# A change to a kernel

A Trainium2 kernel in raw Bass for eight cores. Each change is traced through the code before it is run; then its result is given, and at the end why.

## The inputs

From the reference program:

~~~python
D_MODEL = 1024
BATCH = 1
SEQ = 1024
DEPTH = 2
DEC_BATCH = 8
DEC_SEQ = 4
PAST_LEN = 512
PAGE_SIZE = 128
N_A_LAYERS = DEPTH // 2
N_B_LAYERS = DEPTH - N_A_LAYERS
SSM_GROUP = 16
SSM_GROUPS = D_MODEL // SSM_GROUP
SSM_STATE = 64
DT_MIN = 0.001
DT_MAX = 0.1
N_HEADS = 8
HEAD_DIM = D_MODEL // (2 * N_HEADS)
V_DIM = 2 * HEAD_DIM
Q_DIM = N_HEADS * 2 * HEAD_DIM
KV_DIM = Q_DIM + N_HEADS * V_DIM
D_FF = 4 * D_MODEL
NUM_BUCKETS = 32
MAX_DISTANCE = 128
Q_BLOCK = 128
N_MOD = 6
ALPHA = (2.0 * DEPTH) ** 0.25
BETA = (8.0 * DEPTH) ** -0.25
LN_EPS = 1e-5
NEG_INF = -1e30
kernel_name = "yoco_s5_diffattn_decoder_step"
~~~

The reference program's inputs, by name, type and shape, before any split over the cores:

~~~text
x_prompt: float32 [1, 1024, 1024]
x_sample: float32 [8, 4, 1024]
state_ssm_re: float32 [1, 8, 64, 64]
state_ssm_im: float32 [1, 8, 64, 64]
cache_k: float32 [40, 128, 8, 2, 64]
cache_v: float32 [40, 128, 8, 128]
page_table: int32 [8, 4]
c_prompt: float32 [1, 1024]
c_sample: float32 [8, 1024]
rel_bias: float32 [32, 8]
w_ada: float32 [2, 1024, 6144]
b_ada: float32 [2, 6144]
ln_g: float32 [2, 2, 1024]
ln_b: float32 [2, 2, 1024]
ssm_lam_re: float32 [1, 64, 64]
ssm_lam_im: float32 [1, 64, 64]
ssm_log_dt: float32 [1, 64]
ssm_b_re: float32 [1, 64, 64, 16]
ssm_b_im: float32 [1, 64, 64, 16]
ssm_c_re: float32 [1, 64, 16, 64]
ssm_c_im: float32 [1, 64, 16, 64]
ssm_d: float32 [1, 1024]
ssm_w_glu_a: float32 [1, 1024, 1024]
ssm_w_glu_b: float32 [1, 1024, 1024]
w_ada_kv: float32 [1024, 2048]
b_ada_kv: float32 [2048]
w_kv: float32 [1024, 2048]
attn_w_q: float32 [1, 1024, 1024]
attn_lam: float32 [1, 4, 64]
attn_subln_g: float32 [1, 128]
attn_w_o: float32 [1, 1024, 1024]
mlp_w1: float32 [2, 1024, 4096]
mlp_w2: float32 [2, 4096, 1024]
~~~

## The kernel

This version passes the check below. Parts that the changes do not touch are left out, as marked.

~~~python
import math
from contextlib import ExitStack, contextmanager
import numpy as np
# ... lines 4 to 10 stand in the diff
P = 128
D = 1024
KT = D // P
SEQ = 1024
NCORES = 8
NB, ST = 1, 4
NS = 8
NT = SEQ + NS
OWN = SEQ // NCORES
OT = OWN + NS
NCH = 3
CH = NT // NCH
LASTP = SEQ - 2 * CH
NC2 = 1 + NB
G, GC, NP = 64, 16, 64
GB = P // GC
L = 8
NCK = SEQ // L
H, HD, VD = 8, 64, 128
DFF = 4096
PAGE = 128
# ... lines 32 to 37 stand in the diff
NEG = -1e30
LAM_INIT = 0.8 - 0.6 * math.exp(-0.3)
NMOD = 14
WC = 256
# ... lines 42 to 48 left out
NPT = EIS + 1
class Chain:
    def __init__(self, eng, sem):
        self.eng, self.sem, self.n, self.base = eng, sem, 0, 0
# ... lines 53 to 56 left out
    def turn(self, i, per_turn, before=0):
# ... lines 58 to 92 left out
def params_block(nc, a, m):
    MAG = 12582912.0
    with ExitStack() as c:
        sb = lambda n, s, d=F32: c.enter_context(nc.sbuf_tensor(n, s, d, side="right"))
# ... lines 97 to 101 left out
        rows = sb("prows", [G, NPT, P])
# ... lines 103 to 112 left out
        signal = c.enter_context(semaphores(nc))
        S = lambda n: signal(n)
# ... lines 115 to 136 left out
        for half, (x, y) in enumerate((("ssm_c_re", "ssm_c_im"), ("ssm_c_im", "ssm_c_re"))):
# ... lines 138 to 141 left out
        for half, (x, y) in enumerate((("state_ssm_re", "state_ssm_im"), ("state_ssm_im", "state_ssm_re"))):
# ... lines 143 to 407 left out
    layer, first = divmod(2 * D + n * WC, 6 * D)
    w = a["w_ada"][layer] if layer < 2 else a["w_ada_kv"]
    return w.rearrange("(k p) n -> p k n", p=P)[:, :, first:first + WC]
def ssm_block(nc, a, m):
    with ExitStack() as c:
        sb = lambda n, s, d=F32: c.enter_context(nc.sbuf_tensor(n, s, d, side="right"))
        signal = c.enter_context(semaphores(nc))
        S = lambda n: signal(n)
# ... lines 416 to 424 left out
        low, tz = sb("low", [2 * GC + NC2, GB * (2 * L - 1) * GC]), sb("tz", [P, GB, P])
# ... lines 426 to 432 left out
        before = sb("before", [P, GB, NCK + 1])
# ... lines 434 to 436 left out
        x_in, xs_in, tz_in = S("s_x_in"), S("s_xs_in"), S("s_tz_in")
# ... lines 438 to 450 stand in the diff
        def turns(engine, turn):
# ... lines 452 to 454 left out
        def _(sp):
# ... lines 456 to 493 left out
        def _(pool):
# ... lines 495 to 516 left out
        def _(act):
# ... lines 518 to 529 left out
            def turn(i, s, last):
# ... lines 531 to 545 left out
                act.activation(gys.rearrange("b t (g h) -> b g t h", h=GC),
                               m.ps[0:NB, 2, :].rearrange("b (g t h) -> b g t h", h=GC, t=ST),
# ... lines 548 to 557 stand in the diff
                act.wait_ge(arow_out[n], 16 * (ADA_SLOTS // 4))
        @blk.tensor
        def _(pe):
            pe.sem_inc(g_turned, 1)
# ... lines 562 to 572 left out
            def turn(i, s, last):
# ... lines 574 to 589 left out
                pe.wait_ge(u_out, i + 1)
                for g in range(GB):
                    q = pe.matmul(m.ps[0:GC, 2 + g // 4, (g % 4) * P:(g % 4 + 1) * P], bcur[:, g, :], v1[:, g, 0:L, :],
# ... lines 593 to 599 stand in the diff
                pe.wait_ge(kb_ready, i + 1)
# ... lines 601 to 618 left out
                pe.wait_ge(xs_out, i + 2)
                for t in range(L):
                    pe.transpose(bank(0, t), gy[:, t, :], m.ident[:])
                for t in range(ST):
# ... lines 623 to 629 stand in the diff
            q.then_inc(st_done, 1)
        @blk.vector
        def _(v):
# ... lines 633 to 639 stand in the diff
                v1, h0cur, h0xcur = v1s[:, s], h0s[:, s], h0xs[:, s]
                gsl = bass.ds(i * GB, GB)
# ... lines 642 to 655 left out
            def turn(i, s, last):
# ... lines 657 to 666 left out
                halves = slice(0, NP), slice(NP, P)
# ... lines 668 to 689 left out
                tt(ss[:, :, gsl].rearrange("p b g -> p g b"), t1,
                   m.ps[:, 6, 0:GB * NB].rearrange("p (g b) -> p g b", b=NB), ALU.add).then_inc(xs_out, 1)
# ... lines 692 to 705 stand in the diff
            assert ch.n == PER - first, ch.n
            v.wait_ge(st_done, 1)
            v.tensor_copy(sout[0], m.ps[0:G, 0, 0:P]).then_inc(st_copied, 1)
            v.wait_ge(st_done, 2)
# ... lines 710 to 749 stand in the diff
    w = LASTP if n == NCH - 1 else CH
    gp, gs = (m.modt[:, tile + gate * KT, b:b + 1] for b in range(NC2))
    xt = m.x[:, tile, :]
    if n == NCH - 1:
        ch(v.tensor_tensor(tmp, src[:, w:CH], gs.to_broadcast([P, NS]), ALU.mult))
        ch(v.tensor_tensor(xt[:, SEQ:NT], xt[:, SEQ:NT], tmp, ALU.add))
# ... lines 756 to 770 stand in the diff
        pe.wait_ge(summed, count)
        if i >= 1:
            pe.wait_ge(self.centred, i)
        pe.matmul(m.ps[:, 6, 0:CH], m.ones[:], m.xsum[:, chunk(i)], start=True, stop=True).then_inc(self.mean_done, 1)
    def centre(self, v, m, i):
        v.wait_ge(self.mean_done, i + 1)
        mean = m.ps[:, 6, 0:CH].rearrange("p (o t) -> p o t", o=1).to_broadcast([P, KT, CH])
        v.tensor_tensor(m.x[:, :, chunk(i)], m.x[:, :, chunk(i)], mean, ALU.subtract).then_inc(self.centred, 1)
    def square(self, act, m, i):
        act.wait_ge(self.centred, i + 1)
        act.activation(self.work(m, i), m.x[:, :, chunk(i)], ACT.Square).then_inc(self.squared, 1)
    def variance(self, pe, m, i):
# ... lines 783 to 785 left out
        work = self.work(m, i)
# ... lines 787 to 789 left out
    def deviation(self, act, m, i):
        act.wait_ge(self.var_done, i + 1)
        act.activation(m.xsum[:, chunk(i)], m.ps[:, 7, 0:CH], ACT.Sqrt, bias=m.eps[:]).then_inc(self.std_ready, 1)
    def scale(self, v, ch, m, i):
        v.wait_ge(self.std_ready, i + 1)
        ch(v.reciprocal(m.xsum[:, chunk(i)], m.xsum[:, chunk(i)]))
        rstd = m.xsum[:, chunk(i)].rearrange("p (o t) -> p o t", o=1).to_broadcast([P, KT, CH])
        v.tensor_tensor(m.x[:, :, chunk(i)], m.x[:, :, chunk(i)], rstd, ALU.mult).then_inc(self.scaled, 1)
# ... lines 798 to 830 stand in the diff
    bat = m.bat[:, 2 * KT:NMOD * KT].rearrange("p (t o) -> p t o", o=1).to_broadcast([P, LATE, NC2])
# ... lines 832 to 837 left out
    tt, ts = v.tensor_tensor, v.tensor_scalar
# ... lines 839 to 850 left out
def modulate(v, ch, m, dst, n, tiles=slice(0, KT)):
    parts = ((0, slice(0, OWN)), (1, slice(OWN, TW)))
    wide = lambda x, b, w: x[:, n, tiles, b:b + 1].to_broadcast([P, tiles.stop - tiles.start, w])
    for b, cols in parts:
        q = v.tensor_tensor(dst[:, tiles, cols], m.xo[:, tiles, cols], wide(m.cs, b, cols.stop - cols.start), ALU.mult)
    ch(q)
    for b, cols in parts:
        q = v.tensor_tensor(dst[:, tiles, cols], dst[:, tiles, cols], wide(m.cb, b, cols.stop - cols.start), ALU.add)
    return q
def first_layer_block(nc, a, m, st):
    with ExitStack() as c:
        signal = c.enter_context(semaphores(nc))
# ... lines 863 to 876 stand in the diff
        xrows = m.kt[:].rearrange("p h t -> p (h t)")[:, 0:SEQ // P * D].rearrange("p (t f) -> p t f", f=D)
        tiles = [(m.xsum[0:ST, 0:D], a["x_sample"].rearrange("b t f -> (b t) f"), SEQ, ST)]
# ... lines 879 to 881 left out
        row_bank = lambda t: 2 + 2 * (t % 3) if t < BEFORE else 6
# ... lines 883 to 890 stand in the diff
        ups = [[(f, n) for f in range(HK) for n in range(NCH)] for _ in range(TURNS)]
        ups[0] = [(f, n) for n in range(NCH) for f in range(HK)]
        downs = [[(t, n) for t in range(KT) for n in range(NCH)] for _ in range(TURNS)]
# ... lines 894 to 910 stand in the diff
        cols = lambda w: w.rearrange("(k p) n -> p k n", p=P)
        w1, w2, wk, wq = cols(a["mlp_w1"][0]), cols(a["mlp_w2"][0]), cols(a["w_kv"]), cols(a["attn_w_q"][0])
        def pieces(n):
            if n < W1:
                return glu_halves(a, st, n)
            if n < KV0:
                e, j = divmod(n - W1, 4)
                if j < 2:
                    parts, src = KT, w1[:, :, e * HK * P + j * WC:e * HK * P + (j + 1) * WC]
                else:
                    parts, src = HK, w2[:, e * HK:(e + 1) * HK, (j - 2) * 512:(j - 1) * 512]
            else:
# ... lines 923 to 929 stand in the diff
            for t, (dst, src, _, _) in enumerate(tiles):
                sp.dma_start(dst, src).then_inc(row_in[t], 16)
                if t == 3:
# ... lines 933 to 956 stand in the diff
            sp.dma_start(a["o_v_sample"].rearrange("b t h e -> (b t) (h e)"), m.v[row:row + ST, TT - 1, :]).then_inc(m.stored, 16)
            sp.dma_start(a["o_v_prompt"][0].rearrange("p h e -> p (h e)"), m.v[:, TT - 2, :]).then_inc(m.stored, 16)
            sp.wait_ge(values_in, 16)
            sp.wait_ge(m.stored, 64 + 32 + 32)
        @blk.gpsimd
        def _(pool):
            def add_up(order, g, x_in, count, summed):
# ... lines 964 to 967 left out
                else:
                    pool.wait_ge(summed, order.index((t - 1, n)) + 1)
                    pool.tensor_tensor(m.xsum[:, chunk(n)], m.xsum[:, chunk(n)], m.x[:, t, chunk(n)], ALU.add).then_inc(summed, 1)
            def add_glu(first, last):
                for p in range(first, last):
                    add_up(pairs, p, x_done, p + 1, glu_sums)
# ... lines 974 to 1014 stand in the diff
                act.wait_ge(pair_done, p + 1)
                if p >= 2:
                    act.wait_ge(pair_out, p - 1)
                act.activation(sig[:, p % 2], m.ps[:, 2 * (p % 3) + 1, 0:CH], ACT.Sigmoid).then_inc(sig_ready, 1)
            def squares(e, first, last):
# ... lines 1020 to 1083 stand in the diff
            def gate(p):
                t, n = pairs[p]
                v.wait_ge(sig_ready, p + 1)
                v.tensor_tensor(prod[:, p % 2], m.ps[:, 2 * (p % 3), 0:CH], sig[:, p % 2], ALU.mult).then_inc(pair_out, 1)
                v.wait_ge(pair_out, p + 1)
                gated_add(v, ch, m, prod[:, p % 2], 2, t, n, x_done, tmp[:])
# ... lines 1090 to 1098 stand in the diff
                    t, n = downs[e][g]
                    v.wait_ge(down_done, e * DOWN + g + 1)
                    gated_add(v, ch, m, m.ps[:, g % 6, 0:CH], 5, t, n, bank_free, tmp[:])
            def keep(first, last):
                for g in range(first, last):
                    n, what, t, ck = groups[g]
# ... lines 1105 to 1113 left out
                    elif what == "v":
                        if s == 0 and t == TT - 1:
                            v.wait_ge(m.stored, 64 + 32)
                        q = v.tensor_copy(m.v[:, t, s * WC:(s + 1) * WC], m.ps[:, g % 6, 0:WC])
                    else:
# ... lines 1119 to 1125 stand in the diff
            v.sem_inc(mods_read, 1)
            for n in range(NCH):
                v.wait_ge(rows_copied, tiles_for[n])
                if n == NCH - 1:
                    v.wait_ge(pads, 1)
# ... lines 1131 to 1152 stand in the diff
            v.wait_ge(gained, 1)
            add(0, 0, DOWN)
# ... lines 1155 to 1159 left out
            norm1.centre(v, m, 0)
            add(LAST, 10, 14)
# ... lines 1162 to 1176 stand in the diff
            ch(v.tensor_tensor(m.xo[:], m.xo[:], coef(32), ALU.add))
            modulate(v, ch, m, m.oh, 3).then_inc(modulated, 1)
# ... lines 1179 to 1196 stand in the diff
                for j in range(2):
                    glu_half(p, j)
            def bank(e, g):
                if e * TURN + g >= 6:
                    pe.wait_ge(bank_free, e * TURN + g - 5)
                else:
                    pe.wait_ge(pair_out, len(pairs) - 2 + g // 2)
                return m.ps[:, g % 6, 0:CH]
# ... lines 1205 to 1230 stand in the diff
                    q = pe.transpose(m.ps[0:n, 6 + h // 4, (h % 4) * P:(h % 4 + 1) * P], m.kt[:, h, first:first + n], m.ident[:])
                q.then_inc(turned, 1)
            def project(first, last):
                for g in range(first, last):
                    n, what, t, ck = groups[g]
                    if g == first_q:
                        pe.wait_ge(kv_free, end[KS - 1])
                        turn_keys(P, SEQ - P)
# ... lines 1239 to 1250 stand in the diff
                        pe.wait_ge(kv_free, g - 5)
                    else:
                        pe.wait_ge(bank_free, TURNS * TURN + g - 5)
# ... lines 1254 to 1265 stand in the diff
            def turn_row(t):
                src, _, _, n = tiles[t]
# ... lines 1268 to 1284 left out
            for t in range(BEFORE, len(tiles)):
                turn_row(t)
# ... lines 1287 to 1301 stand in the diff
            norm0.variance(pe, m, 2)
            up(0, 4, UP)
# ... lines 1304 to 1322 left out
def backwards(x):
    step, n = x.ap[-1]
    return bass.AP(x.tensor, x.offset + (n - 1) * step, [*x.ap[:-1], [-step, n]])
def attention_block(nc, a, m):
    with ExitStack() as c:
        sb = lambda n, s, d=F32: c.enter_context(nc.sbuf_tensor("t_" + n, s, d, side="right"))
        signal = c.enter_context(semaphores(nc))
        S = lambda n: signal("t_" + n)
        KB = SEQ // P
        HS = H * ST
        R, RH = P, P // H
# ... lines 1334 to 1361 left out
        ck = a["cache_k"].rearrange("n p h c d -> (n p) (h c d)")
# ... lines 1363 to 1601 left out
def layer_block(nc, a, m):
    with ExitStack() as c:
        sb = lambda n, s, d=F32: c.enter_context(nc.sbuf_tensor("e_" + n, s, d, side="right"))
        signal = c.enter_context(semaphores(nc))
        S = lambda n: signal("e_" + n)
        raw = sb("raw", [P, RING, KT * WC])
        FT = DFF // P
        TPS = WC // P
        hid, relu = sb("hid", [P, FT, TW]), sb("relu", [P, 2, TPS, TW])
        work, sums, std, gain = sb("work", [P, KT, TW]), sb("sums", [P, KT, TW]), sb("std", [P, 2, TW]), sb("gain", [P, 1])
        rows, srows = sb("rows", [P, D]), sb("srows", [ST, D])
        landed = [S(f"landed{i}") for i in range(RING)]
        used, squared, summed, deviated, ready = S("used"), S("squared"), S("summed"), S("deviated"), S("ready")
        added, relu_ready, hid_ready, y_ready, chain = S("added"), S("relu"), S("hid"), S("y"), S("dve")
        half_done, turned, copied, heads_set, inverse, spread = (
            S("half_done"), S("turned"), S("copied"), S("heads_set"), S("inverse"), S("spread"))
# ... lines 1618 to 1786 left out
def program(nc, a):
    with ExitStack() as c:
        sb = lambda n, s, d=F32: c.enter_context(nc.sbuf_tensor(n, s, d))
        m = Mem()
        m.stored = c.enter_context(nc.semaphore("outputs_stored"))
        m.ps = c.enter_context(nc.psum_tensor("ps", [P, 8, 512], F32))
# ... lines 1793 to 1798 left out
        with ExitStack() as held, ExitStack() as keys:
            with ExitStack() as ch:
                with ExitStack() as c1:
# ... lines 1802 to 1809 left out
                    m.spread = sb1("spread", [P, 2, G])
# ... lines 1811 to 1817 stand in the diff
                m.xo, m.oh = sbh(held, "xo", [P, KT, OT]), sbh(held, "oh", [P, KT, OT])
                m.pair = sbh(held, "pair", [P, 4, CH])
                m.q = m.pair[:].rearrange("p n t -> p (n t)")[:, 0:H * OT].rearrange("p (h t) -> p h t", t=OT)
                xv = sbh(keys, "xv", [P, (KT + 1) * NT])
# ... lines 1822 to 1828 stand in the diff
                first_layer_block(nc, a, m, st)
# ... lines 1830 to 1853 left out
    own.update(c_valid=valid, c_keymask=keymask)
    return {name + "_in": np.ascontiguousarray(x) for name, x in own.items()}
def kernel(**inputs):
# ... lines 1857 to 1873 left out
    for name, _ in _OUTS:
        parts = [x["out_" + name] for x in r]
# ... lines 1876 to 1880 left out
~~~

## The check

Each version is built for the chip and then run in the instruction-level simulator with its race detector on. The run must end, and the outputs must be finite and agree with the reference within bounds. A version can fail by a data race, a semaphore race, a deadlock, NaN or inf, wrong values, a read of memory that it has not written, or a refusal by the build. The simulator fills memory that was never written with NaN and refuses most reads of bytes that still belong to an earlier tile.

## Change 1, to the kernel above

~~~diff
--- before.py
+++ after.py
@@ -4,7 +4,6 @@
 import concourse.bass as bass
 from concourse import mybir
 F32 = mybir.dt.float32
-F32R = mybir.dt.float32r
 I32 = mybir.dt.int32
 ALU = mybir.AluOpType
 ACT = mybir.ActivationFunctionType
@@ -32,6 +31,7 @@
 PAST = 512
 NPG = PAST // PAGE
 RING = 12
+SLOTS1 = 8
 TW = OWN + ST
 ALPHA = (2.0 * 2) ** 0.25
 LN_EPS = 1e-5
@@ -438,13 +438,13 @@
         y_done = S("s_y_done")
         u_turned, w_turned, k_done, xx_done, g_turned, st_done = (
             S("s_u_turned"), S("s_w_turned"), S("s_k_done"), S("s_xx_done"), S("s_g_turned"), S("s_st_done"))
-        u_out, w_out, gelu_out, g_hi = S("s_u_out"), S("s_w_out"), S("s_gelu"), S("s_g_hi")
-        gen, kb_ready, pq_ready, xs_out, g_lo, st_copied = (S("s_gen"), S("s_kb"), S("s_pq"), S("s_xs_out"), S("s_g_lo"), S("s_st_cp"))
+        u_out, w_out, gelu_out, h_out = S("s_u_out"), S("s_w_out"), S("s_gelu"), S("s_h_out")
+        gen, kb_ready, pq_ready, xs_out, st_copied = (S("s_gen"), S("s_kb"), S("s_pq"), S("s_xs_out"), S("s_st_cp"))
         rot_ready, rot_used, zero_ready = S("s_rot"), S("s_rot_used"), S("s_zero")
         dve_chain, pool_chain = S("s_dve"), S("s_pool")
         zeros = [(u[:, :, NCK:NU], 0.0), (kb, 0.0), (before[:, :, 0:1], 0.0),
                  (es[:, :, 0:1], 0.0), (ec[:, :, 0:1], 1.0),
-                 (m.hhi[:, :, SEQ + ST:NT].bitcast(F32), 0.0), (m.hlo[:, :, SEQ + ST:NT].bitcast(F32), 0.0)]
+                 (m.h[:, :, SEQ + ST:NT], 0.0)]
         blk = c.enter_context(nc.Block())
         UNITS = ADA_PER // 2
         row_bank = lambda unit: 3 if unit % UNITS == 1 else 7
@@ -548,10 +548,10 @@
                                ACT.Gelu_apprx_tanh).then_inc(gelu_out, 1)
                 keep_row(units[2])
                 act.wait_ge(g_turned, i + 2)
-                act.copy(m.hhi[:, bass.ds(i, 1), 0:SEQ].rearrange("p o (c t) -> p (o t) c", t=L),
+                act.copy(m.h[:, bass.ds(i, 1), 0:SEQ].rearrange("p o (c t) -> p (o t) c", t=L),
                          m.ps[:, 0:2, :].rearrange("p u (t c) -> p (u t) c", c=NCK))
-                act.copy(m.hhi[:, bass.ds(i, 1), SEQ:SEQ + ST].rearrange("p o (b t) -> p (o t) b", t=ST),
-                         m.ps[:, 6, 0:ST].rearrange("p (t b) -> p t b", b=NB)).then_inc(g_hi, 1)
+                act.copy(m.h[:, bass.ds(i, 1), SEQ:SEQ + ST].rearrange("p o (b t) -> p (o t) b", t=ST),
+                         m.ps[:, 6, 0:ST].rearrange("p (t b) -> p t b", b=NB)).then_inc(h_out, 1)
             regroup(0)
             turns(act, turn)
             for n in range(2):
@@ -593,7 +593,8 @@
                                   start=True, stop=True)
                 q.then_inc(k_done, 1)
                 pe.wait_ge(w_out, i + 1)
-                pe.wait_ge(g_lo, i + 1)
+                if i >= 1:
+                    pe.wait_ge(h_out, i)
                 for g in range(GB):
                     pe.matmul(bank(0, g), w[:, g, :], u[:, g, 0:NCK], start=True, stop=True)
                 pe.wait_ge(xs_out, i + 1)
@@ -623,7 +624,7 @@
                     q = pe.transpose(m.ps[:, 6, t * NB:(t + 1) * NB], gys[:, t, :], m.ident[0:NB, 0:NB])
                 q.then_inc(g_turned, 1)
             turns(pe, turn)
-            pe.wait_ge(g_lo, KT + 1)
+            pe.wait_ge(h_out, KT)
             pe.transpose(m.ps[0:G, 0, 0:P], last_state[:], m.ident[:]).then_inc(st_done, 1)
             for b in range(NB):
                 q = pe.transpose(m.ps[0:G, 1 + b // 4, (b % 4) * P:(b % 4 + 1) * P], ss[:, b, :], m.ident[:])
@@ -633,7 +634,6 @@
             ch = Chain(v, dve_chain)
             tt = v.tensor_tensor
             v.sem_inc(rot_used, 1)
-            v.sem_inc(g_lo, 1)
             v.sem_inc(xs_out, 1)
             v.wait_ge(zero_ready, len(zeros))
             def generate(i, s):
@@ -692,14 +692,6 @@
                 v.wait_ge(xs_out, i + 2)
                 if not last:
                     generate(i + 1, 1 - s)
-                v.wait_ge(g_hi, i + 1)
-                for dst, src in (
-                    (lambda x: x[:, bass.ds(i, 1), 0:SEQ].rearrange("p o (c t) -> p (o t) c", t=L),
-                     m.ps[:, 0:2, :].rearrange("p u (t c) -> p (u t) c", c=NCK)),
-                    (lambda x: x[:, bass.ds(i, 1), SEQ:SEQ + ST].rearrange("p o (b t) -> p (o t) b", t=ST),
-                     m.ps[:, 6, 0:ST].rearrange("p (t b) -> p t b", b=NB))):
-                    q = tt(dst(m.hlo), src, dst(m.hhi).bitcast(F32), ALU.subtract)
-                q.then_inc(g_lo, 1)
             generate(0, 0)
             first, PER = ch.n, 12
             turns(v, turn)
@@ -710,40 +702,20 @@
             v.tensor_copy(sout[1], m.ps[0:G, 1, 0:P]).then_inc(st_copied, 1)
 class Stream:
     def __init__(self, nc, c, name):
-        sb = lambda n, d=F32: c.enter_context(nc.sbuf_tensor(f"{name}_{n}", [P, 2, KT * WC], d))
-        self.raw, self.hi, self.lo = sb("wraw"), sb("whi", F32R), sb("wlo", F32R)
+        self.raw = c.enter_context(nc.sbuf_tensor(f"{name}_wraw", [P, SLOTS1, KT * WC], F32))
         signal = c.enter_context(semaphores(nc))
-        self.landed = [signal(f"{name}_landed0"), signal(f"{name}_landed1")]
-        self.hi_ready, self.lo_ready = signal(f"{name}_hi_ready"), signal(f"{name}_lo_ready")
+        self.landed = [signal(f"{name}_landed{n}") for n in range(SLOTS1)]
     def load(self, sp, n, pieces, free=None, count=None):
-        if n >= 2:
-            sp.wait_ge(free or self.lo_ready, count or n - 1)
+        if n >= SLOTS1:
+            sp.wait_ge(free, count)
         for dst, src in pieces:
-            sp.dma_start(dst, src).then_inc(self.landed[n % 2], 16)
+            sp.dma_start(dst, src).then_inc(self.landed[n % SLOTS1], 16)
     def landed_by(self, n):
-        glu = min(n, KT - 2 + n % 2)
-        return 32 * (glu // 2 + 1) + 16 * (n // 2 - glu // 2)
-    def cut_hi(self, act, n, done=None, count=None, slot=None):
-        slot = n if slot is None else slot
-        act.wait_ge(self.landed[slot % 2], self.landed_by(slot))
-        if done is not None:
-            act.wait_ge(done, count)
-        act.copy(self.hi[:, n % 2], self.raw[:, slot % 2]).then_inc(self.hi_ready, 1)
-    def cut_lo(self, pool, n, slot=None):
-        slot = n if slot is None else slot
-        pool.wait_ge(self.hi_ready, n + 1)
-        pool.tensor_tensor(self.lo[:, n % 2], self.raw[:, slot % 2], self.hi[:, n % 2].bitcast(F32),
-                           ALU.subtract).then_inc(self.lo_ready, 1)
-    def wait_landed(self, pe, slot):
-        pe.wait_ge(self.landed[slot % 2], self.landed_by(slot))
-    def wait_cut(self, pe, n):
-        pe.wait_ge(self.lo_ready, n + 1)
+        return sum(32 if i < KT else 16 for i in range(n % SLOTS1, n + 1, SLOTS1))
+    def wait_landed(self, pe, n):
+        pe.wait_ge(self.landed[n % SLOTS1], self.landed_by(n))
     def parts(self, n, k):
-        return tuple(x[:, n % 2].rearrange("p (k n) -> p k n", k=k) for x in (self.hi, self.lo))
-def three_pass(pe, out, lhs, rhs, first, last):
-    pe.matmul(out, lhs[0], rhs[0], start=first, stop=False)
-    pe.matmul(out, lhs[1], rhs[0], start=False, stop=False)
-    return pe.matmul(out, lhs[0], rhs[1], start=False, stop=last)
+        return self.raw[:, n % SLOTS1].rearrange("p (k n) -> p k n", k=k)
 def chunk(n):
     return slice(n * CH, (n + 1) * CH)
 def gated_add(v, ch, m, src, gate, tile, n, free, tmp):
@@ -756,15 +728,15 @@
     v.scalar_tensor_tensor(xt[:, n * CH:n * CH + w], src[:, 0:w], gp, xt[:, n * CH:n * CH + w],
                            ALU.mult, ALU.add).then_inc(free, 1)
 def glu_halves(a, st, t):
-    view = st.raw[:, t % 2].rearrange("p (h k n) -> p h k n", h=2, n=P)
+    view = st.raw[:, t % SLOTS1].rearrange("p (h k n) -> p h k n", h=2, n=P)
     return [(view[:, h], w[0].rearrange("(k p) n -> p k n", p=P)[:, :, t * P:(t + 1) * P])
             for h, w in enumerate((a["ssm_w_glu_a"], a["ssm_w_glu_b"]))]
 class Norm:
-    def __init__(self, S, name, n, pool_tiles):
-        self.n, self.pool_tiles = n, pool_tiles
+    def __init__(self, S, name, n):
+        self.n = n
         (self.mean_done, self.centred, self.squared, self.var_done, self.std_ready, self.scaled, self.samples_ready,
-         self.h_ready, self.hi_ready, self.pool_low, self.dve_low) = (S(f"{name}_{step}") for step in (
-             "mean", "centred", "squared", "var", "std", "scaled", "samples", "h", "hi", "pool_low", "dve_low"))
+         self.h_ready) = (S(f"{name}_{step}") for step in (
+             "mean", "centred", "squared", "var", "std", "scaled", "samples", "h"))
     def work(self, m, i):
         return m.kt[:, :, chunk(i)]
     def mean(self, pe, m, i, summed, count):
@@ -798,33 +770,20 @@
         if i == NCH - 1:
             v.wait_ge(self.scaled, NCH)
             coef = lambda x: x[:, self.n, :, 1:NC2].to_broadcast([P, KT, NS])
-            dst = self.work(m, i)[:, :, LASTP:CH]
+            dst = m.h[:, :, SEQ:NT]
             ch(v.tensor_tensor(dst, m.x[:, :, SEQ:NT], coef(m.cs), ALU.mult))
             v.tensor_tensor(dst, dst, coef(m.cb), ALU.add).then_inc(self.samples_ready, 1)
     def modulate(self, act, m, i):
         act.wait_ge(self.scaled, i + 1)
         width = LASTP if i == NCH - 1 else CH
-        work = self.work(m, i)
         for k in range(KT):
-            q = act.activation(work[:, k, 0:width], m.x[:, k, i * CH:i * CH + width], ACT.Identity,
+            q = act.activation(m.h[:, k, i * CH:i * CH + width], m.x[:, k, i * CH:i * CH + width], ACT.Identity,
                                scale=m.cs[:, self.n, k, 0:1], bias=m.cb[:, self.n, k, 0:1])
         q.then_inc(self.h_ready, 1)
-        act.wait_ge(self.h_ready, i + 1)
+    def wait_input(self, pe, i):
+        pe.wait_ge(self.h_ready, i + 1)
         if i == NCH - 1:
-            act.wait_ge(self.samples_ready, 1)
-        act.copy(m.hhi[:, :, chunk(i)], work).then_inc(self.hi_ready, 1)
-    def low(self, engine, m, i, tiles, done):
-        engine.wait_ge(self.hi_ready, i + 1)
-        engine.tensor_tensor(m.hlo[:, tiles, chunk(i)], self.work(m, i)[:, tiles], m.hhi[:, tiles, chunk(i)].bitcast(F32),
-                             ALU.subtract).then_inc(done, 1)
-    def low_pool(self, pool, m, i):
-        self.low(pool, m, i, slice(0, self.pool_tiles), self.pool_low)
-    def low_dve(self, v, m, i):
-        self.low(v, m, i, slice(self.pool_tiles, KT), self.dve_low)
-    def wait_input(self, pe, i):
-        if self.pool_tiles:
-            pe.wait_ge(self.pool_low, i + 1)
-        pe.wait_ge(self.dve_low, i + 1)
+            pe.wait_ge(self.samples_ready, 1)
 def modulations(v, ch, m):
     tt, ts = v.tensor_tensor, v.tensor_scalar
     LATE = (NMOD - 2) * KT
@@ -863,14 +822,14 @@
         S = lambda n: signal("f_" + n)
         tmp = c.enter_context(nc.sbuf_tensor("f_tmp", [P, NS], F32, side="right"))
         sig, prod = m.pair[:, 0:2], m.pair[:, 2:4]
-        relu, sq = m.pair[:, 0:2], m.pair[:, 2:4]
+        relu, RELU = m.pair, 4
         pair_done, sig_ready, pair_out, x_done, glu_sums = S("pair"), S("sig"), S("pair_out"), S("x_done"), S("glu_sums")
-        up_done, down_done, relu_ready, bank_free, hid_hi, hid_lo, mlp_sums, gained = (
-            S("up"), S("down"), S("relu"), S("free"), S("hid_hi"), S("hid_lo"), S("mlp_sums"), S("gained"))
+        up_done, down_done, relu_ready, bank_free, mlp_sums, gained = (
+            S("up"), S("down"), S("relu"), S("free"), S("mlp_sums"), S("gained"))
         done, kv_free, half_added, values_in = S("done"), S("kv_free"), S("half"), S("values_in")
         turned, copied = S("turned"), S("copied")
         modulated, chain = S("modulated"), S("dve")
-        norm0, norm1 = Norm(S, "n0", 0, 3), Norm(S, "n1", 1, 0)
+        norm0, norm1 = Norm(S, "n0", 0), Norm(S, "n1", 1)
         rows_turned, rows_copied, pads, arows_in, arows_turned, mods_read = (
             S("rows_turned"), S("rows_copied"), S("pads"), S("arows_in"), S("arows_turned"), S("mods_read"))
         LATE = (NMOD - 2) * KT
@@ -883,8 +842,9 @@
         tiles_for = [1 + -(-min(SEQ, (n + 1) * CH) // P) for n in range(NCH)]
         arows = m.tail[0:LATE, 0:NC2 * P].rearrange("r (b f) -> r b f", b=NC2)
         blk = c.enter_context(nc.Block())
-        pairs = [(t, n) for t in range(KT - 2) for n in range(NCH)]
-        pairs += [(t, n) for n in range(NCH) for t in range(KT - 2, KT)]
+        pairs = [(t, n) for t in range(KT - 4) for n in range(NCH)]
+        pairs += [(t, n) for n in range(NCH) for t in range(KT - 4, KT)]
+        ready_at = [pairs.index((KT - 1, n)) + 1 for n in range(NCH)]
         glu_end = [max(p for p, (t, _) in enumerate(pairs) if t == tile) + 1 for tile in range(KT)]
         HK, TURNS, UP, DOWN = 4, DFF // (4 * P), 4 * NCH, KT * NCH
         TURN = UP + DOWN
@@ -894,17 +854,14 @@
         downs[-1] = [(t, n) for n in range(NCH) for t in range(KT)]
         W1, LAST = KT, TURNS - 1
         KV0 = W1 + 4 * TURNS
-        khi, klo = m.kk[:, 0], m.kk[:, 1]
         up_end = lambda e, half: max(g for g, (f, _) in enumerate(ups[e]) if f // 2 == half) + 1
-        last_a = max(g for g, (t, _) in enumerate(downs[-1]) if t < KT // 2) + 1
+        down_end = lambda e, half: max(g for g, (t, _) in enumerate(downs[e]) if t // (KT // 2) == half) + 1
         TT, KS, QS, TPS = SEQ // P + 1, D // WC, D // WC, WC // P
         order = [("k", s) for s in range(KS)] + [(what, s) for s in range(KS) for what in ("q", "v")]
         SLOTS = len(order)
         place = {x: n for n, x in enumerate(order)}
-        cut_of = {n: KV0 + sum(what != "q" for what, _ in order[:n]) for n, (what, _) in enumerate(order) if what != "q"}
-        groups = [(n, "k", t, ck) for ck in range(NCH) for n in range(2) for t in range(TPS)]
-        groups += [(n, what, t, ck) for n, (what, _) in enumerate(order) if n >= 2
-                   for ck in range(NCH if what == "k" else 1) for t in range(TT if what == "v" else TPS)]
+        groups = [(n, "k", t, ck) for ck in range(NCH) for n in range(KS) for t in range(TPS)]
+        groups += [(n, what, t, 0) for n, (what, _) in enumerate(order) if n >= KS for t in range(TT if what == "v" else TPS)]
         end = [max(g for g, x in enumerate(groups) if x[0] == n) + 1 for n in range(SLOTS)]
         first_q = groups.index((place["q", 0], "q", 0, 0))
         rows = m.v[:, TT - 1, :]
@@ -923,7 +880,16 @@
                 what, s = order[n - KV0]
                 s += KS * (what == "v")
                 parts, src = KT, (wq if what == "q" else wk)[:, :, s * WC:(s + 1) * WC]
-            return [(st.raw[:, n % 2].rearrange("p (k n) -> p k n", k=parts), src)]
+            return [(st.parts(n, parts), src)]
+        def freed(n):
+            if n < W1:
+                return pair_done, glu_end[n]
+            if n < KV0:
+                e, j = divmod(n - W1, 4)
+                if j < 2:
+                    return up_done, e * UP + up_end(e, j)
+                return down_done, e * DOWN + down_end(e, j - 2)
+            return done, end[n - KV0]
         @blk.sync
         def _(sp):
             st.load(sp, 0, pieces(0))
@@ -933,24 +899,11 @@
                     for b in range(NC2):
                         sp.dma_start(arows[:, b, :], a["s_mod"][b].rearrange("(r f) -> r f", f=P)).then_inc(arows_in, 16)
                     st.load(sp, 1, pieces(1))
-            def load_projection(n):
-                before = n - 2
-                if before < 0:
-                    st.load(sp, KV0 + n, pieces(KV0 + n))
-                elif order[before][0] == "q":
-                    st.load(sp, KV0 + n, pieces(KV0 + n), done, end[before])
+            for n in range(2, KV0 + SLOTS):
+                if n < SLOTS1:
+                    st.load(sp, n, pieces(n))
                 else:
-                    st.load(sp, KV0 + n, pieces(KV0 + n), st.lo_ready, cut_of[before] + 1)
-            for n in range(2, KV0):
-                st.load(sp, n, pieces(n))
-            for n in range(place["v", 0] + 2):
-                load_projection(n)
-            sp.wait_ge(copied, 1)
-            sp.dma_start(a["o_k_prompt"][0].rearrange("p h c d -> p (h c d)"), rows).then_inc(m.stored, 16)
-            sp.wait_ge(copied, 2)
-            sp.dma_start(a["o_k_sample"].rearrange("b t h c d -> (b t) (h c d)"), m.tail[32:32 + ST]).then_inc(m.stored, 16)
-            for n in range(place["v", 0] + 2, SLOTS):
-                load_projection(n)
+                    st.load(sp, n, pieces(n), *freed(n - SLOTS1))
             sp.wait_ge(kv_free, end[SLOTS - 1])
             row = P - NS
             sp.dma_start(m.vn, m.v[row:row + ST, TT - 1, :]).then_inc(values_in, 16)
@@ -974,41 +927,9 @@
             def add_mlp(first, last):
                 for g in range(first, last):
                     add_up(downs[-1], g, bank_free, LAST * TURN + UP + g + 1, mlp_sums)
-            def hidden_low(e, first, last):
-                for g in range(first, last):
-                    f, n = ups[e][g]
-                    pool.wait_ge(hid_hi, e * UP + g + 1)
-                    pool.tensor_tensor(klo[:, f, chunk(n)], sq[:, g % 2], khi[:, f, chunk(n)].bitcast(F32),
-                                       ALU.subtract).then_inc(hid_lo, 1)
             pool.memset(m.x[:, :, SEQ + ST:NT], 0.0).then_inc(pads, 1)
-            st.cut_lo(pool, 1)
-            for t in range(KT - 2):
-                add_glu(t * NCH, (t + 1) * NCH)
-                st.cut_lo(pool, t + 2)
-            add_glu(18, 22)
-            norm0.low_pool(pool, m, 0)
-            st.cut_lo(pool, W1)
-            add_glu(22, 24)
-            st.cut_lo(pool, W1 + 1)
-            norm0.low_pool(pool, m, 1)
-            hidden_low(0, 0, 4)
-            norm0.low_pool(pool, m, 2)
-            for e in range(TURNS):
-                if e > 0:
-                    st.cut_lo(pool, W1 + 4 * e + 1)
-                half = up_end(e, 0)
-                hidden_low(e, 4 if e == 0 else 0, half)
-                st.cut_lo(pool, W1 + 4 * e + 2)
-                hidden_low(e, half, UP)
-                st.cut_lo(pool, W1 + 4 * e + 3)
-                if e < LAST:
-                    st.cut_lo(pool, W1 + 4 * e + 4)
-            add_mlp(0, last_a)
-            st.cut_lo(pool, KV0)
-            add_mlp(last_a, DOWN)
-            for n in range(1, SLOTS):
-                if n in cut_of:
-                    st.cut_lo(pool, cut_of[n], KV0 + n)
+            add_glu(0, len(pairs))
+            add_mlp(0, DOWN)
         @blk.scalar
         def _(act):
             def sigmoid(p):
@@ -1020,64 +941,46 @@
                 for g in range(first, last):
                     f, n = ups[e][g]
                     act.wait_ge(up_done, e * UP + g + 1)
-                    act.activation(relu[:, g % 2], m.ps[:, g % 6, 0:CH], ACT.Relu).then_inc(relu_ready, 1)
-                    act.wait_ge(bank_free, e * TURN + g + 1)
-                    act.copy(khi[:, f, chunk(n)], sq[:, g % 2]).then_inc(hid_hi, 1)
+                    if g >= RELU:
+                        act.wait_ge(bank_free, e * TURN + g - RELU + 1)
+                    act.activation(relu[:, g % RELU], m.ps[:, g % 6, 0:CH], ACT.Relu).then_inc(relu_ready, 1)
             def keep_rows(first, last):
                 for t in range(first, last):
                     _, _, start, n = tiles[t]
                     act.wait_ge(rows_turned, t + 1)
                     act.mul(m.x[:, :, start:start + n], m.ps[:, row_bank(t):row_bank(t) + 2, :].rearrange("p u (k q) -> p (u k) q", q=P)[:, :, 0:n],
                             ALPHA).then_inc(rows_copied, 1)
-            keep_rows(0, 2)
-            st.cut_hi(act, 0)
-            keep_rows(2, 5)
-            st.cut_hi(act, 1)
-            keep_rows(5, len(tiles))
-            for p in range(21):
+            keep_rows(0, len(tiles))
+            for p in range(ready_at[0] + 1):
                 sigmoid(p)
-                if p + 1 in glu_end:
-                    st.cut_hi(act, pairs[p][0] + 2, pair_done, p + 1)
             norm0.square(act, m, 0)
-            sigmoid(21)
+            sigmoid(ready_at[0] + 1)
             norm0.deviation(act, m, 0)
             norm0.modulate(act, m, 0)
-            st.cut_hi(act, W1, pair_done, glu_end[KT - 2])
-            sigmoid(22)
+            for p in range(ready_at[0] + 2, ready_at[1] + 1):
+                sigmoid(p)
             norm0.square(act, m, 1)
-            sigmoid(23)
-            st.cut_hi(act, W1 + 1, pair_done, glu_end[KT - 1])
+            sigmoid(ready_at[1] + 1)
             norm0.deviation(act, m, 1)
             norm0.modulate(act, m, 1)
+            for p in range(ready_at[1] + 2, len(pairs)):
+                sigmoid(p)
+            squares(0, 0, 1)
             norm0.square(act, m, 2)
-            squares(0, 0, 4)
+            squares(0, 1, 3)
             norm0.deviation(act, m, 2)
             norm0.modulate(act, m, 2)
-            for e in range(TURNS):
-                if e > 0:
-                    st.cut_hi(act, W1 + 4 * e + 1, down_done, e * DOWN)
-                half = up_end(e, 0)
-                squares(e, 4 if e == 0 else 0, half)
-                st.cut_hi(act, W1 + 4 * e + 2, up_done, e * UP + half)
-                squares(e, half, UP)
-                st.cut_hi(act, W1 + 4 * e + 3, up_done, (e + 1) * UP)
-                if e < LAST:
-                    st.cut_hi(act, W1 + 4 * e + 4, down_done, e * DOWN + DOWN // 2)
-            norm1.square(act, m, 0)
-            norm1.deviation(act, m, 0)
-            norm1.modulate(act, m, 0)
-            norm1.square(act, m, 1)
-            st.cut_hi(act, KV0, down_done, LAST * DOWN + last_a)
-            norm1.deviation(act, m, 1)
-            st.cut_hi(act, KV0 + 1, down_done, TURNS * DOWN)
-            norm1.modulate(act, m, 1)
-            norm1.square(act, m, 2)
-            norm1.deviation(act, m, 2)
-            norm1.modulate(act, m, 2)
-            held_by = {cut_of[n]: end[n] for n in cut_of}
-            for n in range(2, SLOTS):
-                if n in cut_of:
-                    st.cut_hi(act, cut_of[n], done, held_by[cut_of[n] - 2], KV0 + n)
+            squares(0, 3, UP)
+            for e in range(1, TURNS):
+                squares(e, 0, UP)
+            for n in range(NCH):
+                norm1.square(act, m, n)
+                norm1.deviation(act, m, n)
+                norm1.modulate(act, m, n)
+            act.wait_ge(copied, 1)
+            act.dma_start(a["o_k_prompt"][0].rearrange("p h c d -> p (h c d)"), rows).then_inc(m.stored, 16)
+            act.wait_ge(copied, 2)
+            act.dma_start(a["o_k_sample"].rearrange("b t h c d -> (b t) (h c d)"), m.tail[32:32 + ST]).then_inc(m.stored, 16)
         @blk.vector
         def _(v):
             ch = Chain(v, chain)
@@ -1090,9 +993,8 @@
             def hidden(e, first, last):
                 for g in range(first, last):
                     v.wait_ge(relu_ready, e * UP + g + 1)
-                    if e * UP + g >= 2:
-                        v.wait_ge(hid_lo, e * UP + g - 1)
-                    v.scalar_tensor_tensor(sq[:, g % 2], m.ps[:, g % 6, 0:CH], 0.0, relu[:, g % 2], ALU.max,
+                    f, n = ups[e][g]
+                    v.scalar_tensor_tensor(m.kk[:, f, chunk(n)], m.ps[:, g % 6, 0:CH], 0.0, relu[:, g % RELU], ALU.max,
                                            ALU.mult).then_inc(bank_free, 1)
             def add(e, first, last):
                 for g in range(first, last):
@@ -1119,7 +1021,6 @@
                         v.tensor_copy(m.q[:, s * TPS + t, OWN:TW], m.ps[:, g % 6, OWN:TW])
                         q = v.tensor_copy(backwards(m.q[:, s * TPS + t, 0:OWN]), m.ps[:, g % 6, 0:OWN])
                     q.then_inc(kv_free, 1)
-            st.cut_lo(v, 0)
             v.wait_ge(arows_turned, 1)
             v.wait_ge(m.stored, 64)
             modulations(v, ch, m)
@@ -1131,22 +1032,23 @@
                 gate(n)
                 if n == 0:
                     coefficients(v, ch, m)
-            for p in range(NCH, 21):
+            for p in range(NCH, ready_at[0] + 1):
                 gate(p)
             norm0.centre(v, m, 0)
-            gate(21)
+            gate(ready_at[0] + 1)
             norm0.scale(v, ch, m, 0)
+            for p in range(ready_at[0] + 2, ready_at[1] + 1):
+                gate(p)
             norm0.centre(v, m, 1)
-            norm0.low_dve(v, m, 0)
-            gate(22)
-            gate(23)
+            gate(ready_at[1] + 1)
             norm0.scale(v, ch, m, 1)
+            for p in range(ready_at[1] + 2, len(pairs)):
+                gate(p)
+            hidden(0, 0, 1)
             norm0.centre(v, m, 2)
-            norm0.low_dve(v, m, 1)
-            hidden(0, 0, 4)
+            hidden(0, 1, 3)
             norm0.scale(v, ch, m, 2)
-            norm0.low_dve(v, m, 2)
-            hidden(0, 4, UP)
+            hidden(0, 3, UP)
             for k in range(KT):
                 q = v.tensor_scalar(m.x[:, k, :], m.x[:, k, :], m.lna[:, k:k + 1], m.lna[:, 32 + k:32 + k + 1], ALU.mult, ALU.add)
             q.then_inc(gained, 1)
@@ -1162,15 +1064,12 @@
             norm1.scale(v, ch, m, 0)
             add(LAST, 14, 18)
             norm1.centre(v, m, 1)
-            norm1.low_dve(v, m, 0)
             add(LAST, 18, 22)
             norm1.scale(v, ch, m, 1)
             add(LAST, 22, DOWN)
             norm1.centre(v, m, 2)
-            norm1.low_dve(v, m, 1)
             keep(0, 4)
             norm1.scale(v, ch, m, 2)
-            norm1.low_dve(v, m, 2)
             ch(v.tensor_copy(m.xo[:], m.x[:, :, NT - OT:NT]))
             coef = lambda o: m.lna[:, o + KT:o + 2 * KT].rearrange("p (k o) -> p k o", o=1).to_broadcast([P, KT, OT])
             ch(v.tensor_tensor(m.xo[:], m.xo[:], coef(0), ALU.mult))
@@ -1179,18 +1078,16 @@
             keep(4, len(groups))
         @blk.tensor
         def _(pe):
-            halves = lambda x: [x[:, h * KT * P:(h + 1) * KT * P].rearrange("p (k n) -> p k n", n=P) for h in range(2)]
             def glu_half(p, j):
                 t, n = pairs[p]
-                st.wait_cut(pe, t)
+                st.wait_landed(pe, t)
                 if p >= 3:
                     pe.wait_ge(pair_out, p - 2)
                 elif p >= 1:
                     pe.wait_ge(rows_copied, BEFORE)
-                hi, lo = halves(st.hi[:, t % 2]), halves(st.lo[:, t % 2])
+                w = st.parts(t, 2 * KT)[:, j * KT:(j + 1) * KT]
                 for k in range(KT):
-                    q = three_pass(pe, m.ps[:, 2 * (p % 3) + j, 0:CH], (hi[j][:, k], lo[j][:, k]),
-                                   [x[:, k, chunk(n)] for x in (m.hhi, m.hlo)], k == 0, k == KT - 1)
+                    q = pe.matmul(m.ps[:, 2 * (p % 3) + j, 0:CH], w[:, k], m.h[:, k, chunk(n)], start=(k == 0), stop=(k == KT - 1))
                 if j == 1:
                     q.then_inc(pair_done, 1)
             def glu(p):
@@ -1205,26 +1102,26 @@
             def up(e, first, last):
                 for g in range(first, last):
                     f, n = ups[e][g]
-                    st.wait_cut(pe, W1 + 4 * e + f // 2)
+                    st.wait_landed(pe, W1 + 4 * e + f // 2)
                     if e == 0 and f == 0:
                         norm0.wait_input(pe, n)
                     w = st.parts(W1 + 4 * e + f // 2, KT)
                     out = bank(e, g)
                     for k in range(KT):
-                        q = three_pass(pe, out, [x[:, k, (f % 2) * P:(f % 2 + 1) * P] for x in w],
-                                       [x[:, k, chunk(n)] for x in (m.hhi, m.hlo)], k == 0, k == KT - 1)
+                        q = pe.matmul(out, w[:, k, (f % 2) * P:(f % 2 + 1) * P], m.h[:, k, chunk(n)],
+                                      start=(k == 0), stop=(k == KT - 1))
                     q.then_inc(up_done, 1)
             def down(e, first, last):
                 for g in range(first, last):
                     t, n = downs[e][g]
-                    st.wait_cut(pe, W1 + 4 * e + 2 + t // 4)
+                    st.wait_landed(pe, W1 + 4 * e + 2 + t // 4)
                     w = st.parts(W1 + 4 * e + 2 + t // 4, HK)
                     out = bank(e, UP + g)
                     for k in range(HK):
                         if t == 0:
-                            pe.wait_ge(hid_lo, e * UP + ups[e].index((k, n)) + 1)
-                        q = three_pass(pe, out, [x[:, k, (t % 4) * P:(t % 4 + 1) * P] for x in w],
-                                       [x[:, k, chunk(n)] for x in (khi, klo)], k == 0, k == HK - 1)
+                            pe.wait_ge(bank_free, e * TURN + ups[e].index((k, n)) + 1)
+                        q = pe.matmul(out, w[:, k, (t % 4) * P:(t % 4 + 1) * P], m.kk[:, k, chunk(n)],
+                                      start=(k == 0), stop=(k == HK - 1))
                     q.then_inc(down_done, 1)
             def turn_keys(n, first):
                 for h in range(H):
@@ -1239,12 +1136,8 @@
                         pe.wait_ge(copied, 1)
                         turn_keys(ST, SEQ)
                         pe.wait_ge(modulated, 1)
-                    if what == "q":
-                        st.wait_landed(pe, KV0 + n)
-                        w = st.raw[:, (KV0 + n) % 2].rearrange("p (k n) -> p k n", k=KT)
-                    else:
-                        st.wait_cut(pe, cut_of[n])
-                        w = st.parts(cut_of[n], KT)
+                    st.wait_landed(pe, KV0 + n)
+                    w = st.parts(KV0 + n, KT)
                     if what == "k" and n == 0 and t == 0:
                         norm1.wait_input(pe, ck)
                     if g >= 6:
@@ -1254,12 +1147,11 @@
                     start = t * P if t < TT - 1 else NT - P
                     cols_ = slice(t * P, (t + 1) * P)
                     for k in range(KT):
-                        x = (m.hhi, m.hlo)
                         ends = k == 0, k == KT - 1
                         if what == "k":
-                            q = three_pass(pe, m.ps[:, g % 6, 0:CH], [y[:, k, cols_] for y in w], [y[:, k, chunk(ck)] for y in x], *ends)
+                            q = pe.matmul(m.ps[:, g % 6, 0:CH], w[:, k, cols_], m.h[:, k, chunk(ck)], start=ends[0], stop=ends[1])
                         elif what == "v":
-                            q = three_pass(pe, m.ps[:, g % 6, 0:WC], [y[:, k, start:start + P] for y in x], [y[:, k, :] for y in w], *ends)
+                            q = pe.matmul(m.ps[:, g % 6, 0:WC], m.h[:, k, start:start + P], w[:, k, :], start=ends[0], stop=ends[1])
                         else:
                             q = pe.matmul(m.ps[:, g % 6, 0:TW], w[:, k, cols_], m.oh[:, k, 0:TW], start=ends[0], stop=ends[1])
                     q.then_inc(done, 1)
@@ -1287,15 +1179,20 @@
                 p, j = divmod(t - BEFORE + 2, 2)
                 glu_half(p, j)
             glu_half(3, 1)
-            for p in range(4, 21):
+            for p in range(4, ready_at[0] + 1):
                 glu(p)
-            norm0.mean(pe, m, 0, glu_sums, pairs.index((KT - 1, 0)) + 1)
-            glu(21)
+            norm0.mean(pe, m, 0, glu_sums, ready_at[0])
+            for p in range(ready_at[0] + 1, ready_at[0] + 3):
+                glu(p)
             norm0.variance(pe, m, 0)
-            glu(22)
-            norm0.mean(pe, m, 1, glu_sums, pairs.index((KT - 1, 1)) + 1)
-            glu(23)
+            for p in range(ready_at[0] + 3, ready_at[1] + 1):
+                glu(p)
+            norm0.mean(pe, m, 1, glu_sums, ready_at[1])
+            for p in range(ready_at[1] + 1, ready_at[1] + 3):
+                glu(p)
             norm0.variance(pe, m, 1)
+            for p in range(ready_at[1] + 3, len(pairs)):
+                glu(p)
             up(0, 0, 1)
             norm0.mean(pe, m, 2, glu_sums, len(pairs))
             up(0, 1, 4)
@@ -1811,7 +1708,7 @@
                     with nc.sbuf_tensor("arows", [NC2, 2, D], F32, side="right") as m.arows:
                         with nc.sbuf_tensor("wada", [P, 2 * NSL, KT, WC], F32, side="right") as m.wada:
                             params_block(nc, a, m)
-                    m.hhi, m.hlo = (ch.enter_context(nc.sbuf_tensor(n, [P, KT, NT], F32R)) for n in ("hhi", "hlo"))
+                    m.h = ch.enter_context(nc.sbuf_tensor("h", [P, KT, NT], F32))
                     ssm_block(nc, a, m)
                 st = Stream(nc, ch, "first")
                 sbh = lambda stack, n, s, d=F32: stack.enter_context(nc.sbuf_tensor(n, s, d, side="right"))
@@ -1822,7 +1719,7 @@
                 m.x = xv[:, 0:KT * NT].rearrange("p (k t) -> p k t", t=NT)
                 m.xsum = xv[:, KT * NT:(KT + 1) * NT]
                 m.v = xv[:, 0:(SEQ // P + 1) * D].rearrange("p (t f) -> p t f", f=D)
-                m.kk = sbh(keys, "kk", [P, 2, H // 2, NT], F32R)
+                m.kk = sbh(keys, "kk", [P, H // 2, NT])
                 m.kt = nc.alloc_sbuf_tensor_at("kt", [P, H, NT], F32, offset=nc.sbuf_top)
                 m.tail = sbh(keys, "tail", [P, D])
                 m.vn = m.tail[0:ST]
~~~

### Trace

1. The diff, in order.
 - Constants: `F32R` goes, `SLOTS1 = 8` comes.
 - `ssm_block`: `m.hhi`/`m.hlo` become `m.h`; `g_hi`/`g_lo` become `h_out`; DVE loses its subtraction; one entry of `zeros` goes.
 - `Stream`: raw ring of 8 slots, 8 `landed` semaphores, no cuts, plain fp32 matmuls.
 - `Norm`: `modulate` and the sample part write `m.h` directly; `wait_input` uses `h_ready` and `samples_ready`.
 - First layer: `relu` is all of `m.pair` (4 slots), `sq` is gone; new `pairs` order, `ready_at`, `down_end`, `groups`, `freed`.
 - SP: one load loop. Pool: the memset of the pads, then sums only. ACT: `squares(0, 0, 1)` before `norm0.square(act, m, 2)`, two output DMAs at its end. DVE: `hidden` writes `m.kk`; `hidden(0, 0, 1)` before `centre` 2. PE: new GLU, mean and variance interleaving.
 - `program`: `m.h` and a smaller `m.kk`.

2. Space. Left side: two 33024-byte tensors become one, and the stream goes from 3 x 16384 = 49152 to 65536 bytes. Net 16640 bytes less. `m.kk` shrinks from 33024 to 16512. No overflow follows from this.

3. SSM banks 0, 1 and 6. ACT reads them into `m.h` and increments `h_out` once per turn. PE waits `h_out >= i` before `bank(0, g)` in turn i >= 1, and `h_out >= KT` = 8 before the final transpose. The old count was i + 1 with one starting increment, the same point. The printed consumers close. What DVE's removed `g_hi` wait ordered besides lies in left-out lines.

4. Stream counts. Tiles 0..7 add 32 each, later ones 16. `landed_by(0)` = 32, `landed_by(8)` = 48, `landed_by(16)` = 64, `landed_by(51)` = slot 3: 32 + 6 x 16 = 128 (n = 3, 11, ..., 51). Load n waits `freed(n - 8)`: load 8 on `pair_done >= 3`; load 16 on `up_done >= 10`, since `ups[0]` puts (1, 2) at index 9; load 42 on tile 34's slot (e = 6, j = 2). For the last turn `down_end(7, 0)` is the index of (3, 2), 19, plus 1 = 20. PE finishes matmuls in order, so each slot is drained before it is refilled. Closed.

5. Views. `st.parts(t, 16)` gives 16 x 128, and `[:, j*8:(j+1)*8]` matches the h, k, n layout of `glu_halves`. The w2 slots are 4 x 512 = 2048. All fit.

6. `pairs`: t 0..3 give p 0..11, then n-major over t 4..7: p 12..15 for chunk 0, 16..19 for chunk 1, 20..23 for chunk 2. `ready_at` = [16, 20, 24]. Is chunk 0 of `m.h` overwritten while GLU reads it? `modulate` 0 waits `scaled >= 1`, which follows `mean` 0 with `glu_sums >= 16`, hence every chunk 0 pair. Closed by `norm0.mean(pe, m, 0, glu_sums, ready_at[0])`. The sample columns 1024..1031 are disjoint from ACT's 688..1023.

7. Deadlock in the GLU tail? PE runs glu 4..16, mean 0, 17, 18, variance 0, 19, 20, mean 1, 21, 22, variance 1, 23, `up(0, 0, 1)`, mean 2. DVE runs gate up to 16, centre 0, gate 17, scale 0, gates 18..20, centre 1, gate 21, scale 1, gates 22, 23, `hidden(0, 0, 1)`, centre 2. ACT runs sigmoids 0..16, square 0, 17, deviation and modulate 0, 18..20, square 1, 21, deviation and modulate 1, 22, 23, `squares(0, 0, 1)`. glu(18) needs `pair_out >= 16`, and glu(22) needs 20; both gates come before the matching scale. No cycle.

8. The four `relu` slots. In a turn, slot g % 4 for g >= 4 waits `bank_free >= e*36 + g - 3`, which is hidden g - 4. For g < 4 and e >= 1, PE's bank wait is `bank_free >= e*36 + g - 5`, past all 12 hiddens of turn e - 1. Closed.

9. Turn 0, g < 4. `relu[:, 0]` is `m.pair[:, 0]`, the bytes of `sig[:, 0]`. The last reader of `sig[:, 0]` is `gate(22)` on DVE (22 % 2 = 0), whose completion makes `pair_out` 23. Does anything hold `act.activation(relu[:, 0], ...)` until 23? Its own wait is `act.wait_ge(up_done, 1)`; `if g >= RELU` adds none at g = 0.

10. What `up_done` 1 implies. `up(0, 0, 1)` waits the weights, `norm0.wait_input(pe, 0)` meaning `h_ready >= 1`, and `pe.wait_ge(pair_out, len(pairs) - 2 + g // 2)` = 22. That covers `gate(21)` only. PE's preceding `glu(23)` waits `pair_out >= 21`; variance 1 waits on a square that ACT makes before `sigmoid(22)`. On ACT, `sigmoid(23)` waits `pair_done >= 24` and `pair_out >= p - 1` = 22. `modulate` 1 waits `scaled` 2, which DVE sets before `gate(22)`. Load 8 waits only `pair_done`. No path carries 23.

11. Does the old version have the same gap? There ACT ran `norm0.square(act, m, 2)` first; it waits `centred >= 3`, and DVE issued centre 2 after `gate(23)`. That wait ordered the reuse. The change moves `squares(0, 0, 1)` ahead of it. So ACT's write of `m.pair[:, 0]` is unordered with DVE's read of `sig[:, 0]` in `gate(22)`. In time the gate may well finish first, but the engines are independent and only semaphores order them, as the Trainium skill's architecture overview says. The next slots, `squares(0, 1, 3)`, follow square 2 and are ordered: slot 1 against `gate(23)` and slot 2 against `prod[:, 0]`.

12. `m.kk` reuse. hidden of turn e writes it after `relu_ready`, after `up_done` of turn e. The left-out PE lines hold the turn order; the old copy into `khi` stood behind the same wait. `down` with t == 0 waits `bank_free` at the index of (k, n) plus 1, so its reads follow the writes. Closed on the printed lines.

13. Projection. `groups` runs chunks outermost over all four k slots, and `wait_input(pe, ck)` stands before n == 0, t == 0 of each chunk, so all of `m.h` is ready before v. The ACT output DMAs wait `copied` 1 and 2, and DVE's `m.stored >= 64 + 32` needs both full. Closed.

14. Weighing. Values, space, ring counts and progress hold in the printed lines. The one fault is the reuse of `m.pair[:, 0]` with no wait for `pair_out` 23. A detector that follows semaphores should report it as a race between ACT's Relu write and DVE's gate read. Some doubt remains, should the detector judge by overlap in time only.

Verdict before the run: it fails with a data race (chance of passing: 14 in 100).

### Result

The version failed with a data race.

~~~text
RaceCondition: Single-core race (core 0)
WRITE(kt_3526) without proper synchronization with prior op WRITE(xv) which is Pool instruction #377, but this WRITE is only synchronized with Pool instructions through #376. The current op is SDMA packets on HWDGE queue of SP (qSPDynamicHW) engines 0,1,2,3,4,5,6,7,8,9,10,11,12,13,14,15 (#186 on engine 0).
Prior Instruction I-3653 :  PL Memset out=[dt.float32@xv_set+1028:[[9288, 128], [1032, 8], [1, 4]]] mode=Const constant=0  update:S[f_pads]++1
Current Instruction I-3542 :  SP DMACopy out=[dt.float32@kt_3526_set+5120:[[8256, 128], [1, 1024]]] in=[dt.float32@x_prompt_in_set+655360:[[1024, 128], [1, 1024]]] queue=qSPDynamicHW mode=Copy oob_is_err=True cce_op=AluOpType.bypass single_packet=False ant_dge_precooked=True  update:S[f_row_in6]+=16
~~~

## Trying a fix

The SP DMA `I-3542` fills row tile 6 at element 5120 of `kt`; Pool's `I-3653` zeroes the pads of `m.x` from element 1028 of `xv`. `m.kt` starts at `nc.sbuf_top`, straight after `m.kk` is allocated, so it overlays `m.kk` and needs 8 x 1032 = 8256 elements. The change cut `m.kk` from 8256 to 4128. Hence element 4128 of `kt` is element 0 of `xv`, and the DMA covers `xv` 992..2015, including the pads. The allocation must again reserve all of `kt`; shape `[P, H, NT]` does, and keeps `m.kk` tiles 0..3 on the same `kt` tiles. Separately, steps 9 to 11 found `relu[:, 0]` overwriting `sig[:, 0]` before `pair_out` 23 is waited for; ACT needs that wait.

~~~diff
--- before.py
+++ after.py
@@ -966,4 +966,5 @@
             for p in range(ready_at[1] + 2, len(pairs)):
                 sigmoid(p)
+            act.wait_ge(pair_out, len(pairs) - 1)
             squares(0, 0, 1)
             norm0.square(act, m, 2)
@@ -1720,5 +1721,5 @@
                 m.xsum = xv[:, KT * NT:(KT + 1) * NT]
                 m.v = xv[:, 0:(SEQ // P + 1) * D].rearrange("p (t f) -> p t f", f=D)
-                m.kk = sbh(keys, "kk", [P, H // 2, NT])
+                m.kk = sbh(keys, "kk", [P, H, NT])
                 m.kt = nc.alloc_sbuf_tensor_at("kt", [P, H, NT], F32, offset=nc.sbuf_top)
                 m.tail = sbh(keys, "tail", [P, D])
~~~

`kt` now ends where `xv` begins. The right side returns to its earlier size, while the left is 16640 bytes smaller, so space should suffice. Hidden chunk 0 and square chunk 2 use disjoint columns of the overlay. ACT's new wait for 23 depends on `gate(22)`, whose sigmoid ACT has already issued, so it adds no cycle. The remaining risk is an ordering in left-out lines that the removed waits supplied, or numerical differences. Chance of passing: 83 in 100.

The patched version passed the check.

The pass confirms that restoring the space under `kt` removes the reported race; the patched version was not run on a chip. The size edit cures the reported race by layout; the added wait only orders two accesses and cannot touch the reported pair. The 16512-byte saving in `m.kk` is given up, and ACT's first Relu can no longer overlap the multiply of `gate(22)`. No run tested the added wait alone, so its need is unproven. "including the pads" holds only for `xv` 1028 to 1031, the pads of the first tile.

## Why change 1 failed

The rule comes from the code's arithmetic: an overlay must not be longer than the space reserved under it, unless the uses of the bytes beyond that space are ordered against its own and neither side still needs what the other overwrites. `alloc_sbuf_tensor_at` reserves none. Before the change `kk` and `kt` were equally long, so the overlay ended exactly where `kk` did.

A chip would be harmed too. `keep_rows` writes `m.x` over row tiles that may not yet be turned, and `Norm.work` later puts squares of `m.x` into `kt`, partly over `m.x` itself.

The trace in hindsight. The verdict named the right kind of failure but not the reported race: steps 9 to 11 decided it on `relu[:, 0]`, which the message does not name.

Step 2 missed the fault: "No overflow follows from this" holds at most for the total. It counted `m.kk` down but never compared it with `kt`, laid over it.

Step 14 is false where it says "Values, space, ring counts and progress hold" and "The one fault"; the overlap is another.

Step 12 says "Closed on the printed lines", yet it leaned on left-out PE lines for the turn order.

The result does not settle the `relu` race, since that was not run alone. The patched version lacks it: ACT waits `pair_out` for `len(pairs) - 1` = 23, the count found missing in step 10.

To carry over. When a change shrinks a tensor, look for another one placed by address over it, as `alloc_sbuf_tensor_at` with `nc.sbuf_top` does here, and compare both sizes in bytes. Where the overlay is longer, find the tensor that its excess bytes reach and check that the uses of the two are ordered and that neither still needs what the other overwrites; less total space can still create an overlap.
